# A change to a kernel

A Trainium2 kernel in Tile. Each change is traced through the code before it is run; then its result is given, and at the end why.

## The inputs

From the reference program:

~~~python
D_MODEL = 4096
BATCH = 1
SEQ = 256
DEPTH = 1
GRID_W = 64
CTX_LEN = 256
DIFF_HEADS = 8
DIFF_QK_DIM = 128
DIFF_V_DIM = 2 * DIFF_QK_DIM
DIFF_QK_W = DIFF_HEADS * 2 * DIFF_QK_DIM
DIFF_WIDTH = DIFF_HEADS * DIFF_V_DIM
RET_HEADS = 8
RET_K_DIM = 128
RET_V_DIM = 256
RET_QK_W = RET_HEADS * RET_K_DIM
RET_WIDTH = RET_HEADS * RET_V_DIM
RET_CHUNK = 128
RET_DECAY_BASE = 5.0
D_MIX = DIFF_WIDTH + RET_WIDTH
O_DQ = 0
O_DK = O_DQ + DIFF_QK_W
O_DV = O_DK + DIFF_QK_W
O_DG = O_DV + DIFF_WIDTH
O_RQ = O_DG + DIFF_WIDTH
O_RK = O_RQ + RET_QK_W
O_RV = O_RK + RET_QK_W
O_RG = O_RV + RET_WIDTH
D_IN_PROJ = O_RG + RET_WIDTH
ROPE_DIM = 128
ROPE_BASE = 10000.0
Q_BLOCK = 128
EPS = 1e-6
kernel_name = "hybrid_diffattn_retention_dit_layer"
_drawn_inputs = setup_inputs
def setup_inputs(seed: int = 0) -> dict:
    key = jax.random.key(seed)
    ks = jax.random.split(key, 20)
    f32 = jnp.float32
    D = D_MODEL
    def nrm(k, shape, s):
        return jax.random.normal(k, shape, f32) * s
    decay_sched = RET_DECAY_BASE + jnp.arange(RET_HEADS, dtype=f32)
    return {
        "x": nrm(ks[0], (BATCH, SEQ, D), 1.0),
        "c": nrm(ks[1], (BATCH, D), 1.0),
        "ctx": nrm(ks[2], (BATCH, CTX_LEN, D), 1.0),
        "c_ctx": nrm(ks[3], (D,), 1.0),
        "norm_w": 1.0 + nrm(ks[4], (DEPTH, D), 0.02),
        "ada_w": nrm(ks[5], (DEPTH, D, 3 * D), D ** -0.5),
        "ada_b": nrm(ks[6], (DEPTH, 3 * D), 0.02),
        "w_in": nrm(ks[7], (DEPTH, D, D_IN_PROJ), D ** -0.5),
        "diff_q_norm_w": 1.0 + nrm(ks[8], (DEPTH, DIFF_QK_DIM), 0.02),
        "diff_k_norm_w": 1.0 + nrm(ks[9], (DEPTH, DIFF_QK_DIM), 0.02),
        "diff_lambda_q1": nrm(ks[10], (DEPTH, DIFF_QK_DIM), 0.1),
        "diff_lambda_k1": nrm(ks[11], (DEPTH, DIFF_QK_DIM), 0.1),
        "diff_lambda_q2": nrm(ks[12], (DEPTH, DIFF_QK_DIM), 0.1),
        "diff_lambda_k2": nrm(ks[13], (DEPTH, DIFF_QK_DIM), 0.1),
        "diff_subln_w": 1.0 + nrm(ks[14], (DEPTH, DIFF_V_DIM), 0.02),
        "ret_decay_fwd": decay_sched[None] + nrm(ks[15], (DEPTH, RET_HEADS), 0.1),
        "ret_decay_bwd": decay_sched[None] + nrm(ks[16], (DEPTH, RET_HEADS), 0.1),
        "ret_norm_w": 1.0 + nrm(ks[17], (DEPTH, RET_V_DIM), 0.02),
        "w_out": nrm(ks[18], (DEPTH, D_MIX, D), D_MIX ** -0.5),
    }
def setup_inputs(seed=0):
    import zlib
    import numpy as np
    out = dict(_drawn_inputs(seed))
    spreads = {}
    factors = {'norm_w': 4.701,
     'diff_q_norm_w': 8.0,
     'diff_k_norm_w': 8.0,
     'diff_lambda_q1': 4.313,
     'diff_lambda_k1': 3.379,
     'diff_lambda_q2': 3.049,
     'diff_lambda_k2': 3.306,
     'diff_subln_w': 8.0,
     'ret_norm_w': 8.0}
    for name, (base, spread) in spreads.items():
        noise = np.random.default_rng([zlib.crc32(name.encode()), seed]).standard_normal(out[name].shape)
        drawn = base * np.exp(spread * noise) if base else spread * noise
        out[name] = __import__('jax').numpy.asarray(drawn.astype(out[name].dtype))
    for name, factor in factors.items():
        out[name] = (out[name] * factor).astype(out[name].dtype)
    return out
~~~

## The kernel

This version passes the check below. Parts that the changes do not touch are left out, as marked.

~~~python
import math
from contextlib import ExitStack, nullcontext
import numpy as np
import concourse.bass as bass
import concourse.tile as tile
from concourse import mybir
from concourse._compat import with_exitstack
F32 = mybir.dt.float32
F32R = mybir.dt.float32r
AF = mybir.ActivationFunctionType
ALU = mybir.AluOpType
AX = mybir.AxisListType
PSUM = bass.MemoryType.PSUM
DRAM = bass.MemoryType.DRAM
P = 128
D = 4096
KT = D // P
L = 256
LC = 256
HA = 8
HB = 8
DK = 128
DV = 256
O_DQ, O_DK, O_DV, O_DG = 0, 2048, 4096, 6144
O_RQ, O_RK, O_RV, O_RG = 8192, 9216, 10240, 12288
EPS = 1e-6
LAM_INIT = 0.8 - 0.6 * math.exp(-0.3 * 0)
QK_SCALE = DK ** -0.5
C_ID, C_SEL, C_J, C_COS, C_SIN, C_END = 0, 128, 130, 514, 770, 1026
CHUNKS = [1, 1] + [2] * 4
K1 = sum(CHUNKS)
LATER = [2, 4, 4, 4, 4, 4]
FILL = 0.9
T_COL = 0.457e-3
T_STEP = {2: 1.49, 4: 2.55}
LEAD = 0.3
NS = 8
ADAB = 6
RAWB = 3
SLOTS = 39
def const_table():
    t = np.zeros((P, C_END), np.float32)
    t[:, C_ID:C_ID + P] = np.eye(P, dtype=np.float32)
    t[:, C_J:C_J + 384] = np.arange(-128, 256, dtype=np.float32)[None, :] - np.arange(P, dtype=np.float32)[:, None]
    n = np.arange(L)
    row = (n // 64).astype(np.float32)
    col = (n % 64).astype(np.float32)
    inv = (np.float32(10000.0) ** (-np.arange(0, 64, 2, dtype=np.float32) / np.float32(64))).astype(np.float32)
    ar = row[:, None] * inv
    ac = col[:, None] * inv
    ang = np.concatenate([ar, ar, ac, ac], axis=-1).astype(np.float32)
    cos = np.cos(ang).astype(np.float32)
    sin = np.sin(ang).astype(np.float32)
    sgn = np.concatenate([-np.ones(32), np.ones(32), -np.ones(32), np.ones(32)]).astype(np.float32)
    sin = sin * sgn
    for r in range(2):
        t[:, C_COS + r * P:C_COS + (r + 1) * P] = cos[r * P:(r + 1) * P]
        t[:, C_SIN + r * P:C_SIN + (r + 1) * P] = sin[r * P:(r + 1) * P]
    for v in range(2):
        for r in range(4):
            t[32 * r + v, C_SEL + v] = 1.0
    return t
@with_exitstack
def hybrid_kernel(es, tc, x, c, ctx, c_ctx, norm_w, ada_w, ada_b, w_in, q_norm_w, k_norm_w,
# ... lines 65 to 72 left out
    cpool = es.enter_context(tc.tile_pool(name="consts", bufs=1, side="left"))
    wpool = es.enter_context(tc.tile_pool(name="w", bufs=2, side="left"))
    a4 = es.enter_context(tc.tile_pool(name="a4", bufs=SLOTS, side="right"))
    mmp = es.enter_context(tc.tile_pool(name="mm", bufs=6, space=PSUM))
    aux = es.enter_context(tc.tile_pool(name="aux", bufs=2, space=PSUM))
    dram = es.enter_context(tc.tile_pool(name="dram", bufs=1, space=DRAM))
    o_dram = dram.tile([HA, P, 2, L], F32, name="o_dram")
    g_dram = dram.tile([1, D], F32, name="g_dram")
    p_dram = {}
    for k in "AB":
        for h in range(8):
            for i in range(3):
                p_dram[f"{k}{h}", i] = dram.tile([P, 2, 512 if k == "A" else 384], F32, name=f"p_dram{k}{h}_{i}")
    def aux_tile(shape, name):
        return aux.tile(shape, F32, name=name, tag="aux")
    def mm_tile(name):
        return mmp.tile([P, 512], F32, name=name, tag="mm")
    tab = cpool.tile([P, C_J], F32, name="tab")
# ... lines 91 to 93 left out
    cT = cpool.tile([P, 2, KT], F32, name="cT")
    modbias = cpool.tile([P, KT, 4], F32, name="modbias")
    nwT = cpool.tile([P, KT], F32, name="nwT")
    ones = cpool.tile([P, P], F32, name="ones")
    nc.vector.memset(ones, 1.0)
    onesr = cpool.tile([P, 32], F32R, name="onesr")
    nc.scalar.copy(onesr, ones[:, 0:32])
    mhalf = cpool.tile([P, 16], F32, name="mhalf")
    nc.vector.memset(mhalf, -0.5)
    neg_lam = cpool.tile([P, 1], F32, name="neg_lam")
    lg = cpool.tile([P, 2, HB], F32, name="lg")
    lg256 = cpool.tile([P, 2, HB], F32, name="lg256")
    def transpose(out_ap, in_ap):
        nc.tensor.transpose(out_ap, in_ap, ident[:in_ap.shape[0], :in_ap.shape[0]])
    raws = [None] * (KT // 2)
    hs = [None] * KT
    def h_hi(kt, a, b):
        return hs[kt][:, 0, a:b]
    def h_lo(kt, a, b):
        return hs[kt][:, 1, a:b]
    def load_x(src, i):
        xt = a4.tile([P, 2, 512], F32, name=f"x{i}", tag="a4")
        nc.sync.dma_start(xt, src[:, i * 512:(i + 1) * 512].rearrange("(r p) n -> p r n", p=P))
        return xt
    NX = D // 512
    xts = [load_x(x, i) for i in range(NX)] + [load_x(ctx, i) for i in range(NX)]
    ada_cm = tc.tile_pool(name="ada", bufs=1, side="left")
    adap = ada_cm.__enter__()
    cpad = adap.tile([P, 2 * KT + 32], F32, name="cpad")
    class Carve:
        def __init__(self, t):
            self.t, self.o = t, 0
        def tile(self, shape, dtype, name=None):
            n = int(np.prod(shape[1:]))
            a = self.t[0:shape[0], self.o:self.o + n]
            self.o += n
            if len(shape) == 3:
                a = a.rearrange("p (a b) -> p a b", a=shape[1])
            return a if dtype == F32 else a.bitcast(dtype)
    if True:
        sp = Carve(wpool.tile([P, 512], F32, name="setup0", tag="wlo", bufs=3))
        cr = sp.tile([64, P], F32, name="cr")
        nc.scalar.dma_start(cr[0:32], c[0].rearrange("(k p) -> k p", p=P))
        nc.scalar.dma_start(cr[32:64], c_ctx.rearrange("(k p) -> k p", p=P))
        st = sp.tile([P, P], F32, name="st")
        nc.scalar.dma_start(st[0:96], ada_b[0].rearrange("(k p) -> k p", p=P))
        nc.scalar.dma_start(st[96:128], norm_w[0].rearrange("(k p) -> k p", p=P))
        ce = sp.tile([64, P], F32, name="ce")
        nc.scalar.activation(ce, cr, AF.Exp, scale=-1.0)
        nc.vector.tensor_scalar(ce, ce, 1.0, None, op0=ALU.add)
        nc.vector.reciprocal(ce, ce)
        nc.vector.tensor_tensor(cr, cr, ce, op=ALU.mult)
        pc = aux_tile([P, 64], "pc")
        transpose(pc, cr)
        nc.vector.tensor_copy(cT.rearrange("p a k -> p (a k)"), pc)
        nc.vector.memset(cpad, 0.0)
        nc.vector.tensor_copy(cpad[:, 0:2 * KT].rearrange("p (k v) -> p v k", v=2), cT)
        pb = aux_tile([P, P], "pb")
        transpose(pb, st)
        for k in range(2):
            nc.vector.tensor_copy(modbias[:, :, k], pb[:, 0:32])
            nc.vector.tensor_scalar(modbias[:, :, 2 + k], pb[:, 32:64], 1.0, None, op0=ALU.add)
        nc.vector.tensor_copy(nwT, pb[:, 96:128])
    c0s = [sum(CHUNKS[:j]) for j in range(len(CHUNKS) + 1)]
    ada_units = []
    for j, cn in enumerate(CHUNKS):
        nk = 8
        for k0 in range(0, KT, nk):
            ada_units.append((j, k0, nk))
    ada_end = [sum(1 for a in ada_units if a[0] <= j) for j in range(len(CHUNKS))]
    def ada_load(c0, cn, k0, name):
        n, m = cn * P, 4 // cn
        t = adap.tile([P, m, 2, n], F32, name=name, tag="adaw", bufs=ADAB)
        for s in range(2):
            nc.sync.dma_start(t[:, :, s], ada_w[k0 * P:(k0 + m) * P, s * D + c0 * P:s * D + c0 * P + n]
                              .rearrange("(k p) n -> p k n", p=P))
        return [t[:, k].rearrange("p s n -> p (s n)") for k in range(m)]
    class Ada:
        def __init__(self):
            self.pos = 0
            self.pa = None
            self.loaded = []
        def load(self):
            p = self.pos + len(self.loaded)
            if p >= len(ada_units):
                return
            j, u0, nk = ada_units[p]
            tiles = []
            for k0 in range(u0, u0 + nk, 4 // CHUNKS[j]):
                tiles += ada_load(c0s[j], CHUNKS[j], k0, f"ada{j}_{k0}")
            self.loaded.append(tiles)
        def unit(self):
            j, u0, nk = ada_units[self.pos]
            n = CHUNKS[j] * P
            if not self.loaded:
                self.load()
            tiles = self.loaded.pop(0)
# ... lines 191 to 194 left out
            for i, k in enumerate(range(nk - 1, -1, -1)):
                g, kt = k % 4, u0 + k
                with nullcontext() if prev is None else tc.issue_after(prev):
                    m = nc.tensor.matmul(self.pa[32 * g:32 * (g + 1), :], cpad[:, 2 * kt:2 * kt + 32], tiles[k],
                                         start=(u0 == 0 and i < 4), stop=(u0 + nk == KT and i >= nk - 4),
                                         tile_position=None)
                prev = m.ins if hasattr(m, "ins") else m
# ... lines 202 to 204 left out
        def finish(self, j):
            cn = CHUNKS[j]
            n = cn * P
            ms = adap.tile([P, 2 * n], F32, name=f"ms{j}", tag="hm")
            nc.scalar.copy(ms, self.pa)
            pm = aux_tile([P, cn, 4], f"pm{j}")
            for k in range(cn):
                for s in range(2):
                    nc.tensor.matmul(pm[:, k, 2 * s:2 * s + 2], ms[:, s * n + k * P:s * n + (k + 1) * P], sel,
                                     start=True, stop=True)
            modulate(c0s[j], cn, pm)
    def modulate(k0, cn, pm):
        md = adap.tile([P, cn, 4], F32, name=f"md{k0}", tag="md")
        nc.vector.tensor_tensor(md, pm, modbias[:, k0:k0 + cn, :], op=ALU.add)
        nc.vector.tensor_tensor(md[:, :, 2:4], md[:, :, 2:4],
                                nwT[:, k0:k0 + cn].unsqueeze(2).broadcast_to([P, cn, 2]), op=ALU.mult)
        for k in range(cn):
            kt = k0 + k
            raw = raws[kt // 2][:, kt % 2]
            t = adap.tile([P, 512], F32, name=f"hm{kt}", tag="hm")
            for s in range(2):
                a, b = s * 256, (s + 1) * 256
                nc.vector.scalar_tensor_tensor(t[:, a:b], raw[:, a:b], md[:, k, 2 + s:3 + s], rbc[:, a:b],
                                               op0=ALU.mult, op1=ALU.mult)
            hs[kt] = a4.tile([P, 2, 512], F32R, name=f"h{kt}", tag="a4")
            for s in range(2):
                a, b = s * 256, (s + 1) * 256
                sh = md[:, k, s:s + 1]
                nc.scalar.activation(h_hi(kt, a, b), t[:, a:b], AF.Identity, bias=sh)
                nc.vector.scalar_tensor_tensor(h_lo(kt, a, b), t[:, a:b], sh, h_hi(kt, a, b).bitcast(F32),
                                               op0=ALU.add, op1=ALU.subtract)
    class Ada2:
        def __init__(self):
            self.work = []
            c0 = K1
            for cn in LATER:
                self.work += [(c0, cn, k) for k in range(0, KT, 4 // cn)]
                c0 += cn
            self.ahead = []
            self.avail = K1
            self.credit = 0.0
            self.it = self.steps()
            self.cost = 0.0
            self.done = False
        def load(self):
            if len(self.ahead) < len(self.work):
                c0, cn, k = self.work[len(self.ahead)]
                self.ahead.append(ada_load(c0, cn, k, f"ada2_{c0}_{k}"))
        def steps(self):
            for _ in range(ADAB - 1):
                self.load()
            for i, (c0, cn, k0) in enumerate(self.work):
                n = cn * P
                if k0 == 0:
                    acc = [a4.tile([P, 2 * n], F32, name=f"acc{c0}_{v}", tag="a4") for v in range(2)]
                for k, w in enumerate(self.ahead[i]):
                    for v in range(2):
                        cv = cT[:, v, k0 + k:k0 + k + 1]
                        if k0 + k == 0:
                            nc.vector.tensor_scalar(acc[v], w, cv, None, op0=ALU.mult)
                        else:
                            nc.vector.scalar_tensor_tensor(acc[v], w, cv, acc[v], op0=ALU.mult, op1=ALU.add)
                    yield T_STEP[cn]
                self.load()
                if i + 1 == len(self.work) or self.work[i + 1][0] != c0:
                    pm = aux_tile([P, cn, 4], f"pm2_{c0}")
                    for q in range(cn):
                        for s in range(2):
                            for v in range(2):
                                nc.tensor.matmul(pm[:, q, 2 * s + v:2 * s + v + 1],
                                                 acc[v][:, s * n + q * P:s * n + (q + 1) * P], ones[:, 0:1],
                                                 start=True, stop=True)
                    modulate(c0, cn, pm)
                    self.avail = c0 + cn
                    yield cn * 2.0 + 1.0
        def spend(self, us):
            self.credit += us
            while self.credit > 0 and not self.done:
                try:
                    self.credit -= next(self.it)
                except StopIteration:
                    self.done = True
    ada = Ada()
    rbc = adap.tile([P, 512], F32, name="rbc")
    pr = aux_tile([P, 512], "pr")
    for half in range(2):
        ss = adap.tile([P, 2, NX], F32, name=f"ss{half}", tag="ss")
        for i in range(NX):
            xt = xts[half * NX + i]
            for r in range(2):
                junk = wpool.tile([P, 512], F32, name=f"junk{half}_{i}_{r}", tag="raw", bufs=RAWB)
                nc.scalar.activation(junk, xt[:, r], AF.Square, accum_out=ss[:, r, i:i + 1])
            for q in range(2):
                g = 2 * i + q
                if half == 0:
                    raws[g] = a4.tile([P, 2, 512], F32, name=f"xr{g}", tag="a4")
                pt = mm_tile(f"xT{half}_{i}_{q}")
                for k in range(2):
                    for r in range(2):
                        transpose(pt[:, (2 * k + r) * P:(2 * k + r + 1) * P], xt[:, r, (2 * q + k) * P:(2 * q + k + 1) * P])
                dst = raws[g][:, :, half * 256:half * 256 + 256]
                nc.vector.tensor_copy(dst, pt.rearrange("p (k t) -> p k t", k=2))
        rs = adap.tile([P, 2], F32, name=f"rs{half}", tag="rs", bufs=2)
        nc.vector.reduce_sum(rs, ss, axis=AX.X)
        nc.vector.tensor_scalar(rs, rs, 1.0 / D, EPS, op0=ALU.mult, op1=ALU.add)
        nc.gpsimd.tensor_tensor(rs, rs, mhalf[:, 0:2], op=ALU.pow)
        for r in range(2):
            rt = 2 * half + r
            dg = adap.tile([P, P], F32, name=f"dg{rt}", tag="hm")
            nc.vector.tensor_scalar(dg, ident, rs[:, r:r + 1], None, op0=ALU.mult)
            nc.tensor.matmul(pr[:, rt * P:(rt + 1) * P], ones, dg, start=True, stop=True)
        ada.load()
    ada.load()
    nc.scalar.copy(rbc, pr)
    def prep(w_ap, segs, kt0, nk, name):
        ncol = sum(s[1] for s in segs)
        raw = wpool.tile([P, nk, ncol], F32, name="raw" + name, tag="raw", bufs=RAWB)
        o = 0
        for off, wd in segs:
            nc.sync.dma_start(raw[:, :, o:o + wd],
                              w_ap[kt0 * P:(kt0 + nk) * P, off:off + wd].rearrange("(k p) n -> p k n", p=P))
            o += wd
        hi = wpool.tile([P, nk, ncol], F32R, name="whi" + name, tag="whi", bufs=3)
        lo = wpool.tile([P, nk, ncol], F32R, name="wlo" + name, tag="wlo", bufs=3)
        nc.scalar.copy(hi, raw)
        nc.vector.tensor_tensor(lo, raw, hi.bitcast(F32), op=ALU.subtract)
        return [(hi[:, k], lo[:, k]) for k in range(nk)]
    def mm_unit(ps, ncol, xhi, xlo, w, nk, first, last, mid):
        for k in range(nk):
            hi, lo = w[k]
            if k > 0 and mid is not None:
                mid()
            for r, pt in enumerate(ps):
                a, b = xhi(k, r), xlo(k, r)
                f = first and k == 0
                e = last and k == nk - 1
                nc.tensor.matmul(pt[:, :ncol], a, hi, start=f, stop=False)
                nc.tensor.matmul(pt[:, :ncol], a, lo, start=False, stop=False)
                nc.tensor.matmul(pt[:, :ncol], b, hi, start=False, stop=e)
    def a_segs(h):
        return ([(O_DK + 256 * h, 256), (O_DV + 256 * h, 256)], [(O_DQ + 256 * h, 256), (O_DG + 256 * h, 256)])
    def b_segs(h):
        return ([(O_RK + 128 * h, 128), (O_RV + 256 * h, 256)], [(O_RQ + 128 * h, 128), (O_RG + 256 * h, 256)])
    class Unit:
        def __init__(self, segs, kt0, nk, ps_get, name, first, last, nrt, w_ap=None, xs=None, after=None, before=None):
            self.__dict__.update(locals())
            self.w = None
        def prepare(self):
            if self.w is None:
                self.w = prep(w_in if self.w_ap is None else self.w_ap, self.segs, self.kt0, self.nk, self.name)
        def run(self, mid=None):
            self.prepare()
            if self.before is not None:
                self.before()
            ncol = sum(s[1] for s in self.segs)
# ... lines 360 to 365 left out
            mm_unit(self.ps_get(), ncol, xhi, xlo, self.w, self.nk, self.first, self.last, mid)
            if self.after is not None:
                self.after()
    def run_units(units):
        it = iter(units)
        nxt = next(it, None)
        if nxt is not None:
            nxt[0].prepare()
        while nxt is not None:
            (u, post), nxt = nxt, next(it, None)
            if nxt is not None:
                nxt[0].prepare()
            u.run()
            post()
    class Bank:
        def __init__(self, name, n):
            self.name, self.n, self.t = name, n, None
        def __call__(self):
            if self.t is None:
                self.t = [mm_tile(f"{self.name}_{i}") for i in range(self.n)]
            return self.t
    evict_flip = [0]
    def evict(dst, src):
        evict_flip[0] ^= 1
        if evict_flip[0]:
            nc.scalar.copy(dst, src)
        else:
            nc.vector.tensor_copy(dst, src)
    ring, turn = [], [0]
    def new_ring(name, n):
        ring[:] = [a4.tile([P, 1024], F32, name=f"{name}{i}", tag="a4") for i in range(n)]
    class Head:
        def __init__(self, kind, h):
            self.kind, self.h = kind, h
            self.ncol = 512 if kind == "A" else 384
            self.name = f"{kind}{h}"
            self.t = [None, None, None]
        def dst(self, rt, qg):
            i = 2 if qg else rt // 2
            if self.t[i] is None:
                if ring:
                    turn[0] = (turn[0] + 1) % len(ring)
                    self.t[i] = ring[turn[0]][:, 0:2 * self.ncol].rearrange("p (r n) -> p r n", r=2)
                else:
                    self.t[i] = a4.tile([P, 2, self.ncol], F32, name=f"kvqg{self.name}_{i}", tag="a4")
            return self.t[i][:, rt % 2, :]
    def head_units(hd, qg, ktseq, part=False, rest=False, tag=""):
        segs = a_segs(hd.h) if hd.kind == "A" else b_segs(hd.h)
# ... lines 414 to 416 left out
        def before():
            load_part(hd, qg)
        def after():
            for rt in range(nrt):
                d = hd.dst(rt, qg)
                if rest:
                    nc.vector.tensor_tensor(d, bank.t[rt][:, :hd.ncol], d, op=ALU.add)
                elif part:
                    nc.scalar.copy(d, bank.t[rt][:, :hd.ncol])
                else:
                    evict(d, bank.t[rt][:, :hd.ncol])
            if part:
                store_part(hd, qg)
        for i, (kt0, nk) in enumerate(ktseq):
            last = i == len(ktseq) - 1
            units.append(Unit(segs[qg], kt0, nk, bank, f"{hd.name}{tag}_{qg}_{kt0}", i == 0, last, nrt,
                              after=after if last else None,
                              before=before if rest and i == max(0, len(ktseq) - 4) else None))
        return units
    def load_part(hd, qg):
        for i in (2,) if qg else (0, 1):
            hd.dst(2 * i, qg)
            nc.sync.dma_start(hd.t[i], p_dram[hd.name, i])
    def store_part(hd, qg=0):
        for i in (2,) if qg else (0, 1):
            nc.scalar.dma_start(p_dram[hd.name, i], hd.t[i])
            hd.t[i] = None
    def pairs(a, b):
        r = []
        while a < b:
            n = min(2, b - a)
            r.append((a, n))
            a += n
        return r
    sheads = [Head("A", h) for h in range(NS)]
    pbank = [mm_tile(f"psP{r}") for r in range(4)]
    rot = [0]
    class SUnit:
        def __init__(self, hd, kt0, nk):
            self.hd, self.kt0, self.nk = hd, kt0, nk
            self.w = None
        def prepare(self):
            if self.w is None:
                self.w = prep(w_in, a_segs(self.hd.h)[0], self.kt0, self.nk, f"{self.hd.name}s{self.kt0}")
        def run(self, mid):
            self.prepare()
            hd, kt0, nk = self.hd, self.kt0, self.nk
            keep = hd is sheads[-1]
            for r in range(4):
                if r == 2:
# ... lines 467 to 469 left out
                else:
                    rot[0] = (rot[0] + 1) % 3
                    nm = f"ps{hd.name}s{kt0}_{r}"
                    pt = aux_tile([P, 512], nm) if rot[0] == 0 else mm_tile(nm)
                for k in range(nk):
                    kt = kt0 + k
                    hi, lo = self.w[k]
                    a, b = h_hi(kt, r * P, (r + 1) * P), h_lo(kt, r * P, (r + 1) * P)
                    f = k == 0 if not keep else kt == 0
                    e = k == nk - 1 if not keep else kt == K1 - 1
                    nc.tensor.matmul(pt, a, hi, start=f, stop=False)
                    nc.tensor.matmul(pt, a, lo, start=False, stop=False)
                    nc.tensor.matmul(pt, b, hi, start=False, stop=e)
                if not keep:
                    d = hd.dst(r, 0)
                    if kt0 == 0:
                        evict(d, pt)
                    else:
                        nc.vector.tensor_tensor(d, pt, d, op=ALU.add)
    per_chunk = []
    for j, cn in enumerate(CHUNKS):
        per_chunk.append([SUnit(hd, kt0, nk) for kt0, nk in pairs(c0s[j], c0s[j] + cn) for hd in sheads])
    def ada_to(f):
        j = min(int(f), len(CHUNKS))
        a = ada_end[j - 1] if j > 0 else 0
        if j < len(CHUNKS):
            a += int((f - j) * (ada_end[j] - a))
        while ada.pos < a:
            ada.unit()
    ada2 = Ada2()
    allu = [(j, i, len(us), u) for j, us in enumerate(per_chunk) for i, u in enumerate(us)]
    for idx, (j, i, n, u) in enumerate(allu):
        ada_to(j + 1 + i / n + LEAD)
        u.prepare()
        if idx + 1 < len(allu):
            allu[idx + 1][3].prepare()
        u.run(mid=lambda: ada_to(j + 1 + (i + 0.5) / n + LEAD))
        if ada.pos == len(ada_units):
            ada2.spend(0.3)
    heads = {f"A{h}": hd for h, hd in enumerate(sheads)}
    for h in range(NS, HA):
        heads[f"A{h}"] = Head("A", h)
    for h in range(HB):
        heads[f"B{h}"] = Head("B", h)
    for hd in sheads[:-1]:
        store_part(hd)
    for r in range(4):
        nc.scalar.copy(sheads[-1].dst(r, 0), pbank[r])
    store_part(sheads[-1])
    kdone = {(nm, qg): K1 if nm[0] == "A" and not qg else 0 for nm in heads for qg in range(2)}
    def first_parts():
        items = [(f"B{h}", 0) for h in range(HB)] + [(f"A{h}", 1) for h in range(HA)] + [(f"B{h}", 1) for h in range(HB)]
        for nm, qg in items + [(f"A{h}", 0) for h in range(HA)]:
            hd = heads[nm]
            a, b = kdone[nm, qg], ada2.avail
            if a < b and not (a > 0 and ada2.done):
                kdone[nm, qg] = b
                nrt = 2 if qg else 4
                spare = FILL * 2 * 3 * nrt * hd.ncol * T_COL - (0.2 + 2 * hd.ncol * 1.05e-3)
                for u in head_units(hd, qg, pairs(a, b), part=True, rest=a > 0, tag=f"p{a}"):
                    yield u, lambda spare=spare: ada2.spend(spare)
    new_ring("ring", 4)
    run_units(first_parts())
    while not ada2.done:
        ada2.spend(1.0)
    ada_cm.__exit__(None, None, None)
    c2_cm = tc.tile_pool(name="consts2", bufs=1, side="left")
    c2 = c2_cm.__enter__()
    tab2 = c2.tile([P, C_END - C_J], F32, name="tab2")
    J = tab2[:, 0:384]
    cosp = tab2[:, C_COS - C_J:C_COS - C_J + 256].rearrange("p (r d) -> p r d", r=2)
    sinp = tab2[:, C_SIN - C_J:C_SIN - C_J + 256].rearrange("p (r d) -> p r d", r=2)
    subln = c2.tile([P, DV], F32, name="subln")
    retnw = c2.tile([P, DV], F32, name="retnw")
    nc.scalar.dma_start(tab2, ctab[:, C_J:C_END])
    nc.scalar.dma_start(subln, subln_w[0].partition_broadcast(P))
    nc.scalar.dma_start(retnw, ret_norm_w[0].partition_broadcast(P))
    nc.vector.tensor_scalar(subln, subln, 0.5 * (1.0 - LAM_INIT), None, op0=ALU.mult)
    nc.vector.tensor_scalar(retnw, retnw, 0.5, None, op0=ALU.mult)
    sp = Carve(wpool.tile([P, 512], F32, name="setup2", tag="raw", bufs=RAWB))
    dec = sp.tile([P, 2, HB], F32, name="dec")
    nc.scalar.dma_start(dec[:, 0], dec_f[0].partition_broadcast(P))
    nc.scalar.dma_start(dec[:, 1], dec_b[0].partition_broadcast(P))
    dflat = dec.rearrange("p a h -> p (a h)")
    n16 = 2 * HB
    two = sp.tile([P, n16], F32, name="two")
    nc.vector.memset(two, 2.0)
    e = sp.tile([P, n16], F32, name="e")
    nc.vector.tensor_scalar(e, dflat, -1.0, None, op0=ALU.mult)
    nc.gpsimd.tensor_tensor(e, two, e, op=ALU.pow)
    z = sp.tile([P, n16], F32, name="z")
    nc.vector.tensor_scalar(z, e, -1.0, 2.0, op0=ALU.mult, op1=ALU.add)
    nc.vector.reciprocal(z, z)
    nc.vector.tensor_tensor(z, z, e, op=ALU.mult)
    z2 = sp.tile([P, n16], F32, name="z2")
    nc.vector.tensor_tensor(z2, z, z, op=ALU.mult)
    acc = sp.tile([P, n16], F32, name="acc")
    nc.vector.memset(acc, 1.0 / 19.0)
    for k in range(17, 0, -2):
        nc.vector.tensor_tensor(acc, acc, z2, op=ALU.mult)
        nc.vector.tensor_scalar(acc, acc, 1.0 / k, None, op0=ALU.add)
    nc.vector.tensor_tensor(acc, acc, z, op=ALU.mult)
    nc.vector.tensor_scalar(acc, acc, -2.0, None, op0=ALU.mult)
    lnv = sp.tile([P, n16], F32, name="lnv")
    nc.vector.tensor_scalar(lnv, e, -1.0, 1.0, op0=ALU.mult, op1=ALU.add)
    nc.scalar.activation(lnv, lnv, AF.Ln)
    small = sp.tile([P, n16], mybir.dt.uint32, name="small")
    nc.vector.tensor_scalar(small, e, 0.5, None, op0=ALU.is_le)
    lgf = lg.rearrange("p a h -> p (a h)")
    nc.vector.select(lgf, small, acc, lnv)
    nc.vector.tensor_scalar(lg256.rearrange("p a h -> p (a h)"), lgf, 256.0, None, op0=ALU.mult)
    sp = Carve(wpool.tile([P, 1024], F32, name="setup1", tag="raw", bufs=RAWB))
    lv = sp.tile([P, 4, DK], F32, name="lv")
    for i, a in enumerate((lq1, lk1, lq2, lk2)):
        nc.scalar.dma_start(lv[:, i], a[0].partition_broadcast(P))
    ls = sp.tile([P, 2], F32, name="ls")
    lp = sp.tile([P, 2, DK], F32, name="lp")
# ... lines 587 to 589 left out
    nc.scalar.activation(ls, ls, AF.Exp)
    nc.vector.tensor_tensor(neg_lam, ls[:, 1:2], ls[:, 0:1], op=ALU.subtract)
    nc.vector.tensor_scalar(neg_lam, neg_lam, -LAM_INIT, None, op0=ALU.add)
    atA_cm = tc.tile_pool(name="attA", bufs=1, side="left")
    at = atA_cm.__enter__()
    wk_b = at.tile([P, DK], F32, name="wk_b")
    wq_b = at.tile([P, DK], F32, name="wq_b")
    nc.scalar.dma_start(wk_b, k_norm_w[0].partition_broadcast(P))
    nc.scalar.dma_start(wq_b, q_norm_w[0].partition_broadcast(P))
    def rope_maps(t, pool, name):
        d = t[:, :, 0:256]
        t1 = pool.tile([P, 2, 2, DK], F32, name="t1" + name, tag="p1")
# ... lines 602 to 609 left out
        nc.vector.tensor_tensor(d4, d4, cosp.unsqueeze(2).broadcast_to([P, 2, 2, DK]), op=ALU.mult)
        nc.vector.tensor_tensor(d4, d4, t1, op=ALU.add)
    def split(hi, lo, src):
        nc.scalar.copy(hi, src)
        nc.vector.tensor_tensor(lo, src, hi.bitcast(F32), op=ALU.subtract)
    def mm3(out_, a, b, start, stop):
        nc.tensor.matmul(out_, a[:, 0], b[:, 0], start=start, stop=False)
        nc.tensor.matmul(out_, a[:, 0], b[:, 1], start=False, stop=False)
        nc.tensor.matmul(out_, a[:, 1], b[:, 0], start=False, stop=stop)
    def silu_gate(g, pool, name):
        eg = pool.tile([P, DV], F32, name="eg" + name, tag="t0")
        nc.scalar.activation(eg, g, AF.Tanh, scale=0.5)
        nc.vector.scalar_tensor_tensor(g, eg, 1.0, g, op0=ALU.add, op1=ALU.mult)
    def attA(hd):
        h = hd.h
        n = hd.name
        kvL, kvC, qg = hd.t
        ss = at.tile([P, 12], F32, name="ss" + n, tag="ss", bufs=2)
        jk = at.tile([P, DK], F32, name="jk" + n, tag="t0")
# ... lines 629 to 632 left out
        rs = at.tile([P, 12], F32, name="rs" + n, tag="rs", bufs=2)
        nc.vector.tensor_scalar(rs, ss, 1.0 / DK, EPS, op0=ALU.mult, op1=ALU.add)
        nc.gpsimd.tensor_tensor(rs, rs, mhalf[:, 0:12], op=ALU.pow)
        qs = at.tile([P, 4], F32, name="qs" + n, tag="qs", bufs=2)
# ... lines 637 to 650 left out
        stt = [at.tile([P, 8], F32, name=f"st{n}{qt}", tag=f"st{qt}", bufs=2) for qt in range(2)]
        for r in range(2):
            silu_gate(qg[:, r, 256:512], at, f"{n}{r}")
        for m in range(2):
# ... lines 655 to 657 left out
            kT = at.tile([P, 2, 512], F32R, name=f"kT{n}_{m}", tag="f4", bufs=2)
# ... lines 659 to 662 left out
            qT = at.tile([P, 2, L], F32R, name=f"qT{n}_{m}", tag="qT")
# ... lines 664 to 670 left out
            for qt in range(2):
# ... lines 672 to 674 left out
                p_ = at.tile([P, 512], F32, name=f"p{n}{qt}{m}", tag=f"p{m}", bufs=2 - m)
# ... lines 676 to 678 left out
                else:
                    nc.vector.reciprocal(st[:, 0:2], st[:, 4:6])
                    nc.vector.scalar_tensor_tensor(st[:, 2:3], st[:, 4:5], st[:, 1:2], neg_lam, op0=ALU.mult, op1=ALU.mult)
                    nc.vector.scalar_tensor_tensor(pa[qt], p_, st[:, 2:3], pa[qt], op0=ALU.mult, op1=ALU.add)
            yield
        yield
        po = aux_tile([P, 2, DV], f"po{n}")
        for half in range(2):
            kv = (kvL, kvC)[half]
            vv = at.tile([P, 2, 2, DV], F32R, name=f"vv{n}{half}", tag="f4", bufs=2)
# ... lines 689 to 691 left out
            for i in range(2):
                for qt in range(2):
                    k0 = (2 * half + i) * P
                    transpose(pt[:, i, qt * P:(qt + 1) * P], pa[qt][:, k0:k0 + P])
            aT = at.tile([P, 2, 2, L], F32R, name=f"aT{n}{half}", tag="f4", bufs=2)
            split(aT[:, 0], aT[:, 1], pt)
            yield
            for qt in range(2):
                for i in range(2):
                    mm3(po[:, qt], aT[:, :, i, qt * P:(qt + 1) * P], vv[:, :, i], half == 0 and i == 0 and qt == 0, half == 1 and i == 1 and qt == 1)
        yield
        for qt in range(2):
            st = stt[qt]
            tt = at.tile([P, DV], F32, name=f"jk2{n}{qt}", tag="t0")
            nc.scalar.activation(tt, po[:, qt], AF.Square, scale=st[:, 0:1], accum_out=st[:, 6:7])
            nc.vector.tensor_scalar(st[:, 6:7], st[:, 6:7], 1.0 / DV, EPS, op0=ALU.mult, op1=ALU.add)
            nc.gpsimd.tensor_tensor(st[:, 7:8], st[:, 6:7], mhalf[:, 0:1], op=ALU.pow)
            nc.vector.tensor_tensor(st[:, 7:8], st[:, 7:8], st[:, 0:1], op=ALU.mult)
# ... lines 710 to 715 left out
    def store_o(ob, slot, pool, n, tag):
# ... lines 717 to 720 left out
        if slot < HA:
            oT = pool.tile([P, 2, L], F32, name="oT" + n, tag=tag, bufs=2 if tag == "x2" else 1)
            evict(oT, pt)
            nc.scalar.dma_start(o_dram[slot], oT)
        else:
            o_t[slot] = a4.tile([P, 2, 2, L], F32R, name=f"o{slot}", tag="a4")
            split(o_t[slot][:, 0], o_t[slot][:, 1], pt)
        yield
    def attB(hd, at):
        h = hd.h
        n = hd.name
        kvL, kvC, qg = hd.t
        dt0 = at.tile([P, 384], F32, name="dt0" + n, tag="x2", bufs=2)
        dt1 = at.tile([P, 384], F32, name="dt1" + n, tag="x2", bufs=2)
        dl = at.tile([P, 384], F32, name="dl" + n, tag="dl")
        dc = at.tile([P, 384], F32, name="dc" + n, tag="dc")
        lf, lb = lg[:, 0, h:h + 1], lg[:, 1, h:h + 1]
        nlb = at.tile([P, 1], F32, name="nlb" + n, tag="nlb", bufs=2)
        nc.vector.tensor_scalar(nlb, lb, -1.0, None, op0=ALU.mult)
        nc.vector.tensor_scalar(dt0, J, 0.0, lf, op0=ALU.max, op1=ALU.mult)
        nc.vector.tensor_scalar(dt1, J, 0.0, nlb, op0=ALU.min, op1=ALU.mult)
        nc.vector.tensor_tensor(dt0, dt0, dt1, op=ALU.add)
        nc.scalar.activation(dl, dt0, AF.Exp)
        yield
        nc.scalar.activation(dt1, J, AF.Exp, scale=lf, bias=lg256[:, 0, h:h + 1])
        nc.scalar.activation(dc, J, AF.Exp, scale=nlb, bias=lg256[:, 1, h:h + 1])
        nc.vector.tensor_tensor(dc, dc, dt1, op=ALU.add)
        yield
        for t, nm in ((kvL, "k"), (qg, "q")):
            t1 = at.tile([P, 2, DK], F32, name=f"rt{n}{nm}", tag="x2", bufs=2)
# ... lines 751 to 755 left out
            nc.vector.tensor_tensor(t[:, :, 0:DK], t[:, :, 0:DK], cosp, op=ALU.mult)
            nc.vector.tensor_tensor(t[:, :, 0:DK], t[:, :, 0:DK], t1, op=ALU.add)
            yield
        for r in range(2):
            silu_gate(qg[:, r, DK:DK + DV], at, f"{n}{r}")
        kT = at.tile([P, 2, 512], F32R, name="kT" + n, tag="f4", bufs=3)
        qT = at.tile([P, 2, L], F32R, name="qT" + n, tag="qT")
# ... lines 763 to 772 left out
        for half in range(2):
            dd = (dl, dc)[half]
            pt = aux_tile([P, 2, L], f"S{n}{half}")
            sf = at.tile([P, 2, L], F32, name=f"sf{n}{half}", tag="x2", bufs=2)
# ... lines 777 to 781 left out
            sd = at.tile([P, 2, 2, L], F32R, name=f"sd{n}{half}", tag="f4", bufs=3)
            split(sd[:, 0], sd[:, 1], sf)
            yield
            vv = at.tile([P, 2, 2, DV], F32R, name=f"vv{n}{half}", tag="f4", bufs=3)
# ... lines 786 to 789 left out
            for qt in range(2):
                for i in range(2):
                    mm3(po[:, qt], sd[:, :, i, qt * P:(qt + 1) * P], vv[:, :, i], half == 0 and i == 0 and qt == 0, half == 1 and i == 1 and qt == 1)
        yield
        for qt in range(2):
            st = at.tile([P, 2], F32, name=f"st{n}{qt}", tag="st", bufs=2)
            tt = at.tile([P, DV], F32, name=f"jk2{n}{qt}", tag="t0")
            nc.scalar.activation(tt, po[:, qt], AF.Square, accum_out=st[:, 0:1])
            nc.vector.tensor_scalar(st[:, 0:1], st[:, 0:1], 1.0 / DV, EPS, op0=ALU.mult, op1=ALU.add)
            nc.gpsimd.tensor_tensor(st[:, 1:2], st[:, 0:1], mhalf[:, 0:1], op=ALU.pow)
            nc.vector.scalar_tensor_tensor(tt, po[:, qt], st[:, 1:2], retnw, op0=ALU.mult, op1=ALU.mult)
            g = qg[:, qt, DK:DK + DV]
            nc.vector.tensor_tensor(g, tt, g, op=ALU.mult)
        yield
        yield from store_o(qg[:, :, DK:DK + DV], HA + h, at, n, "x2")
    GW = 1024
    GATE_STEPS = D // GW * (KT + 1)
    def gate_task():
        def load(v):
            cb, kt = divmod(v, KT)
            raw = graw[v % 3]
            nc.sync.dma_start(raw, ada_w[kt * P:(kt + 1) * P, 2 * D + cb * GW:2 * D + (cb + 1) * GW])
            return raw
        n = D // GW * KT
        graw = [a4.tile([P, GW], F32, name=f"graw{i}", tag="a4") for i in range(3)]
        ahead = [load(0), load(1)]
        for v in range(n):
            cb, kt = divmod(v, KT)
            raw = ahead.pop(0)
            if v + 2 < n:
                ahead.append(load(v + 2))
            if kt == 0:
                acc = a4.tile([P, GW], F32, name=f"gacc{cb}", tag="a4")
                nc.vector.tensor_scalar(acc, raw, cT[:, 0, kt:kt + 1], None, op0=ALU.mult)
            else:
                nc.vector.scalar_tensor_tensor(acc, raw, cT[:, 0, kt:kt + 1], acc, op0=ALU.mult, op1=ALU.add)
            yield
            if kt == KT - 1:
                ah = wpool.tile([P, GW], F32R, name=f"gah{cb}", tag="whi", bufs=3)
                al = wpool.tile([P, GW], F32R, name=f"gal{cb}", tag="wlo", bufs=3)
                split(ah, al, acc)
                gb = a4.tile([P, GW], F32, name=f"gb{cb}", tag="a4")
                nc.scalar.dma_start(gb[0:1], ada_b[0:1, 2 * D + cb * GW:2 * D + (cb + 1) * GW])
                for q in range(GW // 512):
                    pg = aux_tile([P, 512], f"pg{cb}_{q}")
                    for i, a in enumerate((ah, al)):
                        nc.tensor.matmul(pg[0:32], onesr, a[:, q * 512:(q + 1) * 512], start=i == 0, stop=i == 1)
                    nc.vector.tensor_tensor(gb[0:1, q * 512:(q + 1) * 512], pg[0:1, :], gb[0:1, q * 512:(q + 1) * 512], op=ALU.add)
                nc.scalar.dma_start(g_dram[0:1, cb * GW:(cb + 1) * GW], gb[0:1])
                yield
    tasks = []
    def bg_step():
        while tasks:
            try:
                next(tasks[0])
                return
            except StopIteration:
                tasks.pop(0)
    def bg_drain():
        while tasks:
            bg_step()
    gate = gate_task()
    new_ring("ring", 9)
    atB = [None]
    gate_due = [0.0, sum(len(pairs(a, KT)) for a in kdone.values()) - 40]
    bg_due = [0.0]
    def between(u):
        bg_due[0] += u.nk * 3 * u.nrt * sum(g[1] for g in u.segs) * T_COL / (2.8 if len(tasks) < 2 else 2.0)
        while bg_due[0] >= 1:
            bg_due[0] -= 1
            bg_step()
        gate_due[0] += GATE_STEPS / gate_due[1]
        while gate_due[0] >= 1:
            gate_due[0] -= 1
            next(gate, None)
    def to_B():
        bg_drain()
        atA_cm.__exit__(None, None, None)
        atB_cm = tc.tile_pool(name="attB", bufs=1, side="left")
        atB[:] = [atB_cm.__enter__(), atB_cm]
    def rests():
        for nm in [f"A{h}" for h in range(HA)] + [f"B{h}" for h in range(HB)]:
            hd = heads[nm]
            us = []
            for qg in range(2):
                a = kdone[nm, qg]
                if a < KT:
                    us += head_units(hd, qg, pairs(a, KT), rest=a > 0)
                else:
                    load_part(hd, qg)
            def attend(u, hd=hd):
                between(u)
                if hd.name == "B0":
                    to_B()
                tasks.append(attA(hd) if hd.kind == "A" else attB(hd, atB[0]))
# ... lines 885 to 890 left out
    def load_o(slot):
        stg = a4.tile([P, 2, L], F32, name=f"ostg{slot}", tag="a4")
        nc.sync.dma_start(stg, o_dram[slot])
        o_t[slot] = a4.tile([P, 2, 2, L], F32R, name=f"o{slot}", tag="a4")
        split(o_t[slot][:, 0], o_t[slot][:, 1], stg)
    NB = D // 512
    final_units = []
    def out_ends(nb, bank):
        t = []
        def start():
            gt = a4.tile([P, 512], F32, name=f"gt{nb}", tag="a4")
            nc.scalar.dma_start(gt, g_dram[0, nb * 512:(nb + 1) * 512].partition_broadcast(P))
            xt = a4.tile([P, 2, 512], F32, name=f"xr{nb}", tag="a4")
            nc.scalar.dma_start(xt, x[:, nb * 512:(nb + 1) * 512].rearrange("(r p) n -> p r n", p=P))
            t.extend((gt, xt))
        def end():
            gt, xt = t
            ot = a4.tile([P, 2, 512], F32, name=f"ot{nb}", tag="a4")
            for r in range(2):
                nc.vector.tensor_tensor(ot[:, r], bank.t[r], gt, op=ALU.mult)
                nc.vector.tensor_tensor(ot[:, r], ot[:, r], xt[:, r], op=ALU.add)
                nc.scalar.dma_start(out[r * P:(r + 1) * P, nb * 512:(nb + 1) * 512], ot[:, r])
        return start, end
    order = list(range(HA, HA + HB - 1)) + list(range(HA)) + [HA + HB - 1]
    for nb in range(NB):
        bank = Bank(f"psO{nb}", 2)
        start, end = out_ends(nb, bank)
        for i, s in enumerate(order):
            xs = (lambda k, r, s=s: o_t[s][:, 0, k, r * P:(r + 1) * P],
                  lambda k, r, s=s: o_t[s][:, 1, k, r * P:(r + 1) * P])
            last = i == HA + HB - 1
            final_units.append(Unit([(nb * 512, 512)], 2 * s, 2, bank, f"O{nb}_{s}", i == 0, last, 2, w_ap=w_out, xs=xs,
                                    before=start if i == 2 else None, after=end if last else None))
    def between3(i):
        if i < HA:
            load_o(i)
        if i < HA + HB - 1:
            bg_step()
            bg_step()
        if i == HA + HB - 3:
            bg_drain()
    run_units((u, lambda i=i: between3(i)) for i, u in enumerate(final_units))
    atB[1].__exit__(None, None, None)
    c2_cm.__exit__(None, None, None)
_INS = ["x", "c", "ctx", "c_ctx", "norm_w", "ada_w", "ada_b", "w_in", "diff_q_norm_w", "diff_k_norm_w",
        "diff_lambda_q1", "diff_lambda_k1", "diff_lambda_q2", "diff_lambda_k2", "diff_subln_w",
        "ret_decay_fwd", "ret_decay_bwd", "ret_norm_w", "w_out"]
_OUTS = [((1, 256, 4096), "float32")]
def kernel(**inputs):
# ... lines 940 to 944 left out
    for name, a in data:
        arrays[f"in_{name}_dram"] = a
        args.append(nc.dram_tensor(f"in_{name}_dram", a.shape, mybir.dt.from_np(a.dtype), kind="ExternalInput").ap())
    for i, (shape, dtype) in enumerate(_OUTS):
        dt = mybir.dt.from_np(np.dtype(dtype))
        args.append(nc.dram_tensor(f"out_{i}_dram", shape, dt, kind="ExternalOutput").ap())
    with tile.TileContext(nc, schedule_with_timeline_sim=True) as tc:
        hybrid_kernel(tc, *args)
    r = _run(nc, [arrays], core_ids=[0])
    return r.results[0]["out_0_dram"]
~~~

## The check

Each version is built for the chip and then run in the instruction-level simulator with its race detector on. The run must end, and the outputs must be finite and agree with the reference within bounds. A version can fail by a data race, a semaphore race, a deadlock, NaN or inf, wrong values, a read of memory that it has not written, or a refusal by the build. The simulator fills memory that was never written with NaN and refuses most reads of bytes that still belong to an earlier tile. Tile gives a tile its slot at its first write; tiles of one tag take their slots in the order in which the code first writes them, while other ready work may be reordered; a deadlock over slots is found when the kernel is built.

## Change 1, to the kernel above

~~~diff
--- before.py
+++ after.py
@@ -27,14 +27,14 @@
 LAM_INIT = 0.8 - 0.6 * math.exp(-0.3 * 0)
 QK_SCALE = DK ** -0.5
 C_ID, C_SEL, C_J, C_COS, C_SIN, C_END = 0, 128, 130, 514, 770, 1026
-CHUNKS = [1, 1] + [2] * 4
+CHUNKS = [1, 1] + [2] * 7
 K1 = sum(CHUNKS)
-LATER = [2, 4, 4, 4, 4, 4]
-FILL = 0.9
+LATER = [4, 4, 4, 4]
+FILL = 0.8
 T_COL = 0.457e-3
 T_STEP = {2: 1.49, 4: 2.55}
 LEAD = 0.3
-NS = 8
+NS = 7
 ADAB = 6
 RAWB = 3
 SLOTS = 39
@@ -260,10 +260,11 @@
                 for k, w in enumerate(self.ahead[i]):
                     for v in range(2):
                         cv = cT[:, v, k0 + k:k0 + k + 1]
-                        if k0 + k == 0:
-                            nc.vector.tensor_scalar(acc[v], w, cv, None, op0=ALU.mult)
-                        else:
-                            nc.vector.scalar_tensor_tensor(acc[v], w, cv, acc[v], op0=ALU.mult, op1=ALU.add)
+                        with in_turn():
+                            if k0 + k == 0:
+                                nc.vector.tensor_scalar(acc[v], w, cv, None, op0=ALU.mult)
+                            else:
+                                nc.vector.scalar_tensor_tensor(acc[v], w, cv, acc[v], op0=ALU.mult, op1=ALU.add)
                     yield T_STEP[cn]
                 self.load()
                 if i + 1 == len(self.work) or self.work[i + 1][0] != c0:
@@ -316,6 +317,9 @@
         ada.load()
     ada.load()
     nc.scalar.copy(rbc, pr)
+    last_lo = [None]
+    def in_turn():
+        return tc.issue_after(last_lo[0])
     def prep(w_ap, segs, kt0, nk, name):
         ncol = sum(s[1] for s in segs)
         raw = wpool.tile([P, nk, ncol], F32, name="raw" + name, tag="raw", bufs=RAWB)
@@ -327,7 +331,8 @@
         hi = wpool.tile([P, nk, ncol], F32R, name="whi" + name, tag="whi", bufs=3)
         lo = wpool.tile([P, nk, ncol], F32R, name="wlo" + name, tag="wlo", bufs=3)
         nc.scalar.copy(hi, raw)
-        nc.vector.tensor_tensor(lo, raw, hi.bitcast(F32), op=ALU.subtract)
+        m = nc.vector.tensor_tensor(lo, raw, hi.bitcast(F32), op=ALU.subtract)
+        last_lo[0] = m.ins if hasattr(m, "ins") else m
         return [(hi[:, k], lo[:, k]) for k in range(nk)]
     def mm_unit(ps, ncol, xhi, xlo, w, nk, first, last, mid):
         for k in range(nk):
@@ -516,10 +521,11 @@
     for r in range(4):
         nc.scalar.copy(sheads[-1].dst(r, 0), pbank[r])
     store_part(sheads[-1])
-    kdone = {(nm, qg): K1 if nm[0] == "A" and not qg else 0 for nm in heads for qg in range(2)}
+    kdone = {(nm, qg): K1 if heads[nm] in sheads and not qg else 0 for nm in heads for qg in range(2)}
     def first_parts():
-        items = [(f"B{h}", 0) for h in range(HB)] + [(f"A{h}", 1) for h in range(HA)] + [(f"B{h}", 1) for h in range(HB)]
-        for nm, qg in items + [(f"A{h}", 0) for h in range(HA)]:
+        items = [(f"A{h}", 0) for h in range(NS, HA)] + [(f"B{h}", 1) for h in range(HB)]
+        items += [(f"B{h}", 0) for h in range(HB)] + [(f"A{h}", 1) for h in range(HA)]
+        for nm, qg in items + [(f"A{h}", 0) for h in range(NS)]:
             hd = heads[nm]
             a, b = kdone[nm, qg], ada2.avail
             if a < b and not (a > 0 and ada2.done):
@@ -820,9 +826,11 @@
                 ahead.append(load(v + 2))
             if kt == 0:
                 acc = a4.tile([P, GW], F32, name=f"gacc{cb}", tag="a4")
-                nc.vector.tensor_scalar(acc, raw, cT[:, 0, kt:kt + 1], None, op0=ALU.mult)
+                with in_turn():
+                    nc.vector.tensor_scalar(acc, raw, cT[:, 0, kt:kt + 1], None, op0=ALU.mult)
             else:
-                nc.vector.scalar_tensor_tensor(acc, raw, cT[:, 0, kt:kt + 1], acc, op0=ALU.mult, op1=ALU.add)
+                with in_turn():
+                    nc.vector.scalar_tensor_tensor(acc, raw, cT[:, 0, kt:kt + 1], acc, op0=ALU.mult, op1=ALU.add)
             yield
             if kt == KT - 1:
                 ah = wpool.tile([P, GW], F32R, name=f"gah{cb}", tag="whi", bufs=3)
~~~

### Trace

1. The diff, hunk by hunk.
 - Constants: CHUNKS has nine entries, so K1 = 2 + 14 = 16. LATER is four 4s (16 more columns). FILL is 0.8 and NS is 7. These touch the a4 slots (39), adaw, the mm and aux banks, and the pacing.
 - Ada2.steps: the two accumulate operations are wrapped in `in_turn()`.
 - `last_lo` and `in_turn` are new names.
 - `prep` records the `lo` subtract.
 - kdone is K1 for heads in `sheads`; first_parts has a new item order.
 - gate_task: its accumulates are wrapped in the same way.

2. Coverage of the 32 column blocks. K1 = 16, and Ada2 starts with `c0 = K1` and goes through c0 = 16, 20, 24, 28, ending at 32. Each cn = 4 group has `range(0, KT, 1)`, 32 works of one [P,1,2,512] tile (4 KiB), the same adaw size as cn = 2. `T_STEP` has key 4. The DMA columns end at s*D + 4096. Every h tile is produced once.

3. Does the kept PSUM accumulation still start and stop properly? `sheads[-1]` is now A6. Its start is at kt == 0, and `e = ... kt == K1 - 1` is kt = 15, the second block of pair (14, 2). One start and one stop per pbank tile. The other six heads use f = (k == 0) and e = (k == nk-1) per pair; kt0 == 0 evicts and later pairs add into `d`. The aux/mm rotation makes 24 turns per pair, and each `pt` is read before the next unit, so six mm buffers (four of them pbank) still serve.

4. Does a4 overflow 39 slots in the first phase? The 16 xts and 16 raws make 32. All xts are read before `rbc`, which every h needs. With h0: 1 + 16 raws + 12 kv tiles (six non-kept heads × 2) = 29. At K = 16: 16 h + 8 raws + 12 = 36, or 37 while raws[7] is still held. NS = 8 would have added two.

5. Ada2 adds acc during that phase. `ada_to` reaches 9 at j = 7, i = 5 (8 + 0.714 + 0.3 = 9.01). Spends then occur for i = 5, 6 and for j = 8, i = 0..6: nine times 0.3 = 2.7. The first step costs 2.55; credit is again positive at the ninth spend (0.15), so two steps are emitted. Only one acc pair exists: 38 slots, at most 39 with raws[7] held. No Ada2 modulate is reached there. Then `store_part(hd)` releases the 12 tiles before the two tiles of `sheads[-1].dst(r, 0)` are first written. It fits.

6. Slots in first_parts: new_ring gives 4. At the start 16 + 8 + 2 + 4 = 30. In the last group 28 h + 2 raws + 2 acc + 4 ring = 36; by h31, with acc and raws[15] counted as still held, 32 + 1 + 2 + 4 = 39. That is still within the pool.

7. Slots in rests: ring 9, graw 3, gacc 1, gb 1 = 14. With all 32 h tiles this would be 46. Are h0..15 dead by then? Rests use `pairs(a, KT)` with a = kdone, and every entry is at least 16: sheads kv begin at 16, and every other entry, A7 kv included, meets `a < b` with a = 0 and gets b = ada2.avail ≥ 16. So 16 h + 14 = 30, below the earlier 22 + 14 at K1 = 10.

8. Is A7 complete, now that it is not in `sheads`? `heads[f"A{h}"] = Head("A", h)` for h in range(NS, HA) makes it. Its first item has rest = False, so `after` copies all four banks into two ring tiles and stores them to p_dram["A7", 0] and ["A7", 1], which the setup loop allocates. In rests its units have rest = True and `load_part` reads these back. The write precedes the read, under the same key.

9. `in_turn()` and None. `last_lo = [None]` is filled by the first `prep`. The first `ada2.spend` follows `u.prepare()`, so the instruction exists. The gate also runs after prepares. The names are closures bound before `ada2.spend` runs, although the class body comes earlier. Each `with` closes before its `yield`, so no context stays open across other code.

10. Can the added edges make a cycle? Each edge goes from an accumulate to an earlier `lo` on the same VectorE. That `lo` waits for raw, hi and a wlo slot. In run_units `nxt[0].prepare()` makes lo(u+1) before u.run(); its slot is that of lo(u-2), whose matmuls were emitted earlier. Those matmuls need h tiles whose modulate was also emitted earlier. Each of these dependencies points backwards in code, so no chain of them returns to the accumulate.

11. The gate takes one whi and one wlo slot (`gah`, `gal`). Live around it: lo(u+1), gal, and lo(u), whose matmuls are already emitted: three of three. The next prepare takes the slot of lo(u), and gal's matmuls are emitted in the same generator step. The edge on gacc only points to lo(u+1), which is older. Nor does NoSync remove any data wait: the acc read-after-write and the graw reuse are still ordered by Tile's own tracking.

12. Is gate_due sane? `sum(...) - 40` must be positive and at most the number of rest units, or the gate would be late. Spares at FILL 0.8: A kv 3.217, B kv 2.363, A qg 0.971, B qg 0.678 per unit. Group ends come at about 78.9, 169.5, 260 and 351. A7 kv ends at 25.7, B qg at 69 (all b = 16), B0 kv at 88, B1–B4 get b = 20, B5–B7 24, A0–A6 qg 28, A7 qg about 32. Remaining pairs: 8 + 64 + 8 + 24 + 12 + 14 + 0 + 56 = 186, minus 40 = 146. GATE_STEPS = 132 is spread over 146 of 186 units, so g_dram is written before the output section.

13. Could a rest ring tile be reloaded before an older head's attention is emitted? A head takes three of nine tiles, so the fourth head collides with the first. A0–A6 now run 8 kv units (5.6 each) and about 2 qg units, about 50 µs, or 18 or more bg steps each. B5–B7 run 4 × 4.2 + 8 × 2.1 = 33.6, 12 to 17 steps each, and two whole heads lie between. A7's qg `load_part` is emitted by lookahead before A6's last unit and takes A4's tile, about 98 µs of rest work (35 steps) after A4's task is queued. Printed attA yields are far fewer. The lines after `tasks.append` and parts of attA and attB are left out, so the exact step count is not closed here; the printed pacing gives margin.

14. Operand legality: no new operand shapes appear. The accumulates keep SBUF operands, all starting at partition 0, so the VectorE two-input quadrant hazard in the Trainium skill (VectorE: DVE Perf Modes) does not arise. PSUM zero-region behaviour is unchanged per tile.

15. Weighing. No certain fault was found. The tightest new pressure is a4 during the last shared-head chunk: 38 to 39 of 39, closed by NS = 7 and by only two Ada2 steps being emitted there. The riskiest new access is the reload of A7's partial kv, closed by its `store_part` in first_parts. What remains is the ring reuse of step 13 and a tight schedule. The forecast is that it passes.

Verdict before the run: it passes the check (chance of passing: 83 in 100).

### Result

The version passed the check. It also gave the right result on a Trainium2 chip.

## Why change 1 passed

A near version deadlocked:

~~~text
DeadlockException: Deadlock detected!
Tile ring4_8339 (needed by I-8822, InstDMACopy from kernel.py::439) is waiting for a slot of tag 'a4' of pool 'a4' (bufs=39); all of that tag's slots are held by gacc0_8456, graw0_8450, graw1_8451, graw2_8452, h0_574, h10_2557, h11_2565, h12_2929, h13_2937, h14_3277, h15_3285, h16_4844, h17_4852, h18_4860, h19_4868, h1_811, h20_6276, h21_6284, h22_6292, h23_6300, h24_7583, h25_7591, h26_7599, h27_7607, h28_8239, h29_8247, h2_1093, h30_8255, h31_8263, h3_1101, h4_1441, h5_1449, h6_1813, h7_1821, h8_2185, h9_2193, ring1_8336, ring2_8337, ring3_8338.
[cut]
~~~

From that version to this one (the hunks that bear on the fault; 4 others are left out):

~~~diff
--- before.py
+++ after.py
@@ -519,5 +524,6 @@
     kdone = {(nm, qg): K1 if heads[nm] in sheads and not qg else 0 for nm in heads for qg in range(2)}
     def first_parts():
-        items = [(f"A{h}", 0) for h in range(NS, HA)] + [(f"B{h}", 0) for h in range(HB)]
+        items = [(f"A{h}", 0) for h in range(NS, HA)] + [(f"B{h}", 1) for h in range(HB)]
+        items += [(f"B{h}", 0) for h in range(HB)] + [(f"A{h}", 1) for h in range(HA)]
         for nm, qg in items + [(f"A{h}", 0) for h in range(NS)]:
             hd = heads[nm]
~~~

The easiest place to break is the a4 pool when `new_ring("ring", 9)` joins the gate tiles in the rests. `pairs(a, KT)` starts at `kdone`, so any entry left at 0 keeps h0 to h15 alive until its rest units have read them.

The near version's `items` held only kv parts: A from NS up, then B. No `(…, 1)` entry was ever run, so every qg entry of `kdone` stayed 0 and the rests still needed all 32 h tiles.

The message shows this. The held list is 32 h tiles, gacc0, graw0 to graw2 and ring1 to ring3: 32 + 1 + 3 + 3 = 39 of `bufs=39`. ring4, needed by a DMA copy (likely the one in `load_part`), finds no slot. The likely reason that none frees is that later qg units, through B7, still read h0.

The passing version adds `[(f"B{h}", 1) for h in range(HB)]` and `[(f"A{h}", 1) for h in range(HA)]`. With a = 0 the test `a < b` holds, so each entry ends at 16 or more, and h0 to h15 are released. The kernel before the change listed both qg groups too, so with K1 = 10 every entry ended at 10 or more and h0 to h9 were dead in its rests. The rule, one slot held until all accessors are done, is how Tile releases a slot, and the held list fits it.

The trace in hindsight. The forecast was right. Step 7 decided it: it asked "Are h0..15 dead by then?" and closed it with `kdone`, whose qg entries are advanced by the very `items` lines that separate the near version; the `kdone` line itself is the same in both.

Step 7's total is short: "So 16 h + 14 = 30" leaves out the `o_t[slot]` tiles that attB tasks write in a4, up to eight (38 at most by this sum; not run). Step 15's tightest point, "during the last shared-head chunk: 38 to 39", stands among the new pressures, since step 6's equal 39 at h31 comes from a last group of four and a ring of four that the kernel before the change had too; the near failure, however, came in the rests.

The pass settles that the slots fit and that ring reuse in step 13, which rested partly on left-out attA and attB lines, did no harm here. The counts in steps 5, 12 and 13 recompute.

To carry over. When the work items of a first pass over shared tiles change, check that every consumer, here each (head, qg) pair, still advances its `kdone`, since one left at 0 keeps the early tiles alive beside the next phase's slots.
